# A change to a kernel

A Trainium2 kernel in Tile for eight cores. Each change is traced through the code before it is run; then its result is given, and at the end why.

## The inputs

From the reference program:

~~~python
D_MODEL = 2048
BATCH = 1
SEQ = 256
DEPTH = 2
CHUNK = 64
Q_BLOCK = 128
EPS = 1e-6
N_BRANCH = 3
BRANCH_WIDTH = D_MODEL // 2
A_NOPE = 128
A_ROPE = 64
A_V = 128
A_HEADS = BRANCH_WIDTH // A_V
A_Q_RANK = D_MODEL // 4
A_KV_RANK = D_MODEL // 8
A_ROPE_THETA = 10000.0
B_DK = 64
B_DV = 128
B_HEADS = BRANCH_WIDTH // B_DV
B_ROT = B_DK // 4
B_ROPE_THETA = 500000.0
C_DH = 128
C_HEADS = BRANCH_WIDTH // C_DH
C_LEFT_CHUNKS = 8
C_BAND = (C_LEFT_CHUNKS + 1) * CHUNK
C_REL_MAX = 128
C_N_REL = (CHUNK - 1) + C_REL_MAX + 1
IN_SPLITS = (A_Q_RANK, A_KV_RANK, A_ROPE, BRANCH_WIDTH,
             B_HEADS * 2 * B_DK, B_HEADS * 2 * B_DK, B_HEADS * B_DV, BRANCH_WIDTH,
             C_HEADS * C_DH, C_HEADS * C_DH, C_HEADS * C_DH, BRANCH_WIDTH,
             N_BRANCH * D_MODEL)
D_IN = sum(IN_SPLITS)
SPLIT_POINTS = tuple(int(v) for v in np.cumsum(IN_SPLITS)[:-1])
kernel_name = "hybrid_mla_diff_chunkband_block"
_drawn_inputs = setup_float32
def setup_float32(seed: int = 0) -> dict:
    key = jax.random.key(0)
    ks = jax.random.split(key, 18)
    def nrm(k, shape, scale):
        return jax.random.normal(k, shape, jnp.float32) * scale
    def gain(k, shape):
        return 1.0 + 0.02 * jax.random.normal(k, shape, jnp.float32)
    return {
        "x": nrm(ks[0], (BATCH, SEQ, D_MODEL), 1.0),
        "g_pre": gain(ks[1], (DEPTH, D_MODEL)),
        "w_in": nrm(ks[2], (DEPTH, D_MODEL, D_IN), D_MODEL ** -0.5),
        "a_g_cq": gain(ks[3], (DEPTH, A_Q_RANK)),
        "a_g_ckv": gain(ks[4], (DEPTH, A_KV_RANK)),
        "a_w_uq": nrm(ks[5], (DEPTH, A_Q_RANK, A_HEADS * (A_NOPE + A_ROPE)), A_Q_RANK ** -0.5),
        "a_w_ukv": nrm(ks[6], (DEPTH, A_KV_RANK, A_HEADS * (A_NOPE + A_V)), A_KV_RANK ** -0.5),
        "a_g_q": gain(ks[7], (DEPTH, A_NOPE + A_ROPE)),
        "a_g_k": gain(ks[8], (DEPTH, A_NOPE + A_ROPE)),
        "b_g_q": gain(ks[9], (DEPTH, B_DK)),
        "b_g_k": gain(ks[10], (DEPTH, B_DK)),
        "b_lam": nrm(ks[11], (DEPTH, 4, B_DK), 0.1),
        "b_g_sub": gain(ks[12], (DEPTH, B_DV)),
        "c_g_q": gain(ks[13], (DEPTH, C_DH)),
        "c_g_k": gain(ks[14], (DEPTH, C_DH)),
        "c_rel_bias": nrm(ks[15], (DEPTH, C_HEADS, C_N_REL), 0.2),
        "w_branch": nrm(ks[16], (DEPTH, N_BRANCH, BRANCH_WIDTH, D_MODEL), BRANCH_WIDTH ** -0.5),
        "w_out": nrm(ks[17], (DEPTH, D_MODEL, D_MODEL), D_MODEL ** -0.5),
    }
def setup_float32(seed=0):
    import zlib
    import numpy as np
    out = dict(_drawn_inputs(seed))
    spreads = {}
    factors = {'g_pre': 3.761,
     'a_g_cq': 8.0,
     'a_g_ckv': 8.0,
     'a_g_q': 8.0,
     'a_g_k': 8.0,
     'b_g_q': 7.198,
     'b_g_k': 6.957,
     'b_g_sub': 8.0,
     'c_g_q': 8.0,
     'c_g_k': 8.0,
     'c_rel_bias': 4.613}
    for name, (base, spread) in spreads.items():
        noise = np.random.default_rng([zlib.crc32(name.encode()), seed]).standard_normal(out[name].shape)
        drawn = base * np.exp(spread * noise) if base else spread * noise
        out[name] = jnp.asarray(drawn.astype(out[name].dtype))
    for name, factor in factors.items():
        out[name] = (out[name] * factor).astype(out[name].dtype)
    return out
def setup_inputs():
    return {k: jnp.asarray(v).astype(jnp.bfloat16) for k, v in setup_float32(0).items()}
~~~

## The kernel

This version passes the check below. Parts that the changes do not touch are left out, as marked.

~~~python
# ... lines 1 to 4 stand in the diff
from concourse import mybir
BF = mybir.dt.bfloat16
F32 = mybir.dt.float32
FR = mybir.dt.float32r
F16 = mybir.dt.float16
I32 = mybir.dt.int32
ALU = mybir.AluOpType
ACTF = mybir.ActivationFunctionType
AX = mybir.AxisListType
EPS = 1e-6
NEG = -1e30
GROUPS = [list(range(8))]
# ... lines 17 to 29 left out
def _constants():
    bf = ml_dtypes.bfloat16
    tf = np.zeros((2, 128, 528), np.float32)
    tb = np.zeros((2, 128, 256), np.float32)
    cb, sb = _rope_table(16, 500000.0)
# ... lines 35 to 57 left out
    ca, sa = _rope_table(64, 10000.0)
# ... lines 59 to 62 left out
    cc = np.zeros((128, 1664), np.float32)
# ... lines 64 to 81 left out
def kernel(tc, ins, outs):
    nc = tc.nc
    out = outs[0]
    V, S, T, G, SP = nc.vector, nc.scalar, nc.tensor, nc.gpsimd, nc.sync
    mm = T.matmul
    def mmx(*a, **k):
        return T.matmul(*a, skip_group_check=True, **k)
    tfn, tbn, cfn, ccn = _constants()
    tf_d = nc.inline_tensor(tfn, "tcon_f")
    tb_d = nc.inline_tensor(tbn, "tcon_b")
    cf_d = nc.inline_tensor(cfn, "ccon_f")
    cc_d = nc.inline_tensor(ccn, "ccon_b")
    rel_d = nc.dram_tensor("rel_ext", [4, 384], BF)
    with tc.sbuf_pool(name="const", bufs=1) as cp, tc.sbuf_pool(name="wts", bufs=1) as wp, \
            tc.sbuf_pool(name="work", bufs=1) as kp, tc.psum_pool(name="ps", bufs=1) as pp:
# ... lines 97 to 103 stand in the diff
        x = ins["x"]
        xn = []
        xv = x[0].rearrange("(t p) n -> p t n", p=128)
        ccb = cp.tile([128, 1664], BF, name="ccb")
        SP.dma_start(out=ccb[:, 0:128], in_=cc_d[:, 0:128])
        for c in range(2):
# ... lines 110 to 115 left out
        SP.dma_start(out=gp[0:32, :], in_=ins["g_pre"].rearrange("l (k p) -> (l k) p", p=128))
        tabs = cp.tile([4, 192], BF, name="tabs")
        SP.dma_start(out=tabs[:], in_=ins["c_rel_bias"].rearrange("l h n -> (l h) n"))
# ... lines 119 to 137 left out
        pid = SP.partition_id()
        par = SP.snap(pid & 1)
        half = SP.snap(pid >> 1)
        bc_off = SP.snap(par * 4096 + half * 256)
        ident, flip = ccb[:, 0:128], ccb[:, 128:256]
        maskf = ccb[:, 512:768]
        maskq, maskk = ccb[:, 768:1024], ccb[:, 1024:1280]
        selq, selk = ccb[:, 1280:1408], ccb[:, 1408:1536]
        rotA = ccb[:, 384:512]
        w_in = ins["w_in"]
        W = [{}, {}]
        wvs = [w_in[l].rearrange("(k p) n -> p k n", p=128) for l in range(2)]
        def load_l(l):
            d, wv = W[l], wvs[l]
            t = wp.tile([128, 16, 128], BF, name="wL")
            G.memset(t[:, :, 104:128], 0.0)
            SP.dma_start(out=t[:, :, 0:64], in_=wv[:, :, bass.ds(pid * 64, 64)])
            SP.dma_start(out=t[:, :, 64:96], in_=wv[:, :, bass.ds(pid * 32 + 512, 32)])
            SP.dma_start(out=t[:, :, 96:104], in_=wv[:, :, bass.ds(pid * 8 + 768, 8)])
            d["L"] = [t]
        def load_qk(l):
            d, wv = W[l], wvs[l]
            d["Q"], d["K"] = [], []
            for c in range(4):
                ks = slice(c * 4, c * 4 + 4)
                for nm, s in (("Q", 0), ("K", 1)):
# ... lines 164 to 177 stand in the diff
        def load_u(l):
            d = W[l]
            t = wp.tile([128, 4, 256], BF, name="wUQ")
            V.memset(t[:, :, 128:256], 0.0)
            tr = wp.tile([128, 4, 192], BF, name="wUQr")
            for t_ in range(4):
                SP.dma_start(out=tr[:, t_, :], in_=ins["a_w_uq"][l].rearrange("(r t p) n -> t r p n", r=8, t=4)[t_])
            d["UQc"] = (t, tr)
            d["UQ"] = t
            t = wp.tile([128, 2, 256], BF, name="wUKV")
            for t_ in range(2):
                SP.dma_start(out=t[:, t_, :], in_=ins["a_w_ukv"][l].rearrange("(r t p) n -> t r p n", r=8, t=2)[t_])
            d["UKV"] = t
        def copy_u(l):
            t, tr = W[l]["UQc"]
# ... lines 193 to 214 stand in the diff
            for n in (1, 2, 0):
                t = wp.tile([128, 8, 256], BF, name=f"wB{n}")
                SP.dma_start(out=t[:], in_=ins["w_branch"][l, n].rearrange("(k p) n -> p k n", p=128))
                d["BR"][n] = t
            d["O"] = []
# ... lines 220 to 223 left out
        load_l(0)
        for a_ in names[4:]:
            load_param(SP, *a_)
        SP.dma_start(out=rel_d[:, :], in_=ext[:])
        load_qk(0)
        hk = rel_d[0:1, :]
# ... lines 230 to 237 stand in the diff
        G.dma_start(out=vec[0:2, 0:64], in_=ins["a_g_cq"][:, bass.ds(gid * 64, 64)])
        G.dma_start(out=vec[0:2, 64:96], in_=ins["a_g_ckv"][:, bass.ds(gid * 32, 32)])
        G.dma_start(out=vec[30:32, :], in_=ins["g_pre"][1:2, bass.ds(gid * 256, 256)].rearrange("o (c p) -> (o c) p", p=128))
        for a_ in names[0:4]:
            load_param(G, *a_)
        G.dma_start(out=ccb[:, 128:1664], in_=cc_d[:, 128:1664])
        tff = cp.tile([128, 528], F32, name="tff")
        G.dma_start(out=tff[:], in_=tf_d[bass.ds(gpar, 1), :, :].rearrange("o p n -> p (o n)"))
        tbb = cp.tile([128, 256], BF, name="tbb")
        G.dma_start(out=tbb[:], in_=tb_d[bass.ds(gpar, 1), :, :].rearrange("o p n -> p (o n)"))
        lamb = wk([128, 512], BF, "t1", 6)
        G.dma_start(out=lamb[:], in_=ins["b_lam"].rearrange("l f d -> (l f d)").partition_broadcast(128))
        cff = cp.tile([128, 640], F32, name="cff")
        G.dma_start(out=cff[:], in_=cf_d[:, :])
        xs = wk([128, 2, 256], BF, "t1", 6)
        G.dma_start(out=xs[:], in_=xv[:, :, bass.ds(gid * 256, 256)])
# ... lines 254 to 257 left out
        m01 = [tff[:, 514:515], tff[:, 515:516]]
        alpha, qsc = tff[:, 516:517], tff[:, 517:518]
# ... lines 260 to 262 left out
        epst = cp.tile([128, 1], F32, name="epst")
# ... lines 264 to 266 left out
        xg = [cp.tile([128, 8, 256], F16, name=f"xg{c}") for c in range(2)]
        xlo = [cp.tile([128, 8, 256], F16, name=f"xlo{c}", tag=f"exA{c}") for c in range(2)]
        stG = cp.tile([128, 8, 2], F32, name="stG")
# ... lines 270 to 273 left out
        stat0 = cp.tile([128, 2, 4], F32, name="stat0")
# ... lines 275 to 277 left out
        for tb in range(2):
# ... lines 279 to 288 left out
        for tb in range(2):
# ... lines 290 to 309 left out
            o128 = cp.tile([128, 128], FR, name="o128")
# ... lines 311 to 313 left out
            ones64F = cp.tile([128, 128], FR, name="ones64F")
# ... lines 315 to 342 left out
            Fb = cp.tile([128, 4, 256], BF, name="Fb")
# ... lines 344 to 365 left out
                V.tensor_scalar(tmp[:, 0:1], gcol("cq", l), flagC, None, op0=ALU.mult)
                V.scalar_tensor_tensor(gg[:, 4:5], gcol("bq", l), flagB, tmp[:, 0:1], op0=ALU.mult, op1=ALU.add)
                V.tensor_scalar(tmp[:, 1:2], gcol("ck", l), flagC, None, op0=ALU.mult)
# ... lines 369 to 391 left out
            layer_tables(0)
        def bc2(ap, n=2):
            return ap.unsqueeze(1).to_broadcast([128, n, 256])
        def v2(t, n=256):
            return t.rearrange("p (a b) -> p a b", b=n)
# ... lines 397 to 404 stand in the diff
            def xk(r, cb):
                return xg[cb][:, r, :]
            def wc(lst, r, cb):
                kb = 2 * r + cb
                per = 16 // len(lst)
                return lst[kb // per][:, kb % per]
            pair = l == 0
            wdt, wtag = (F32, "f") if pair else (F16, "h")
            last = {}
            def split(src, tag, p=slice(0, 128), n=512, dt=F16, eng=None):
                hi = wk([128, n], dt, tag + "h", 1)
                S.copy(hi[p, :], src)
                lo = wk([128, n], dt, {"qA": "q0l", "kA": "q1l"}.get(tag, tag + "l"), 1)
                last["v"] = V.tensor_tensor(lo[p, :], src, hi[p, :], op=ALU.subtract)
# ... lines 419 to 438 stand in the diff
            with tc.collective(replica_groups=GROUPS, shared_outs=[t[:] for t in latG], sems=np_) as cc:
# ... lines 440 to 522 stand in the diff
                zc = wk([128, 512], F32, "fzc", 2)
                V.tensor_scalar(zc[:, 0:n * 256], z[:, 0:n * 256], -40.0, None, op0=ALU.max)
                S.activation(zc[:, 0:n * 256], zc[:, 0:n * 256], ACTF.Exp, scale=-1.0)
                S.activation(zc[:, 0:n * 256], zc[:, 0:n * 256], ACTF.Ln, bias=onet[:])
                if dst is not None:
                    S.activation(dst, zc[:, 0:n * 256], ACTF.Exp, scale=-1.0)
# ... lines 529 to 626 stand in the diff
                V.tensor_tensor(krs[:], latG[0][:, 6, :], latG[1][:, 6, :], op=ALU.add)
                V.tensor_copy(krf[:], krs[:])
                krs = krs[:]
# ... lines 630 to 703 stand in the diff
                return gB[h % 2][:, 2 * (h // 2) + (n - 1), :]
            with tc.collective(replica_groups=GROUPS, shared_outs=[yG[0][:], yG[1][:]], sems=2) as cc:
                ninc = []
                def project(n, cb):
                    psY = (acc if cb == 0 else sm)("psY")
# ... lines 709 to 714 left out
                for cb in range(2):
                    ta, tb_ = project(1, cb), project(2, cb)
                    V.tensor_tensor(ta[:], ta[:], tb_[:], op=ALU.add)
                    part.append(ta)
                for cb in range(2):
                    t = project(0, cb)
                    yl = wk([128, 256], F16, f"yl{cb}", 1)
                    V.tensor_tensor(yl[:], part[cb][:], t[:], op=ALU.add)
# ... lines 723 to 728 stand in the diff
                for cb in range(2):
                    for ob in range(2):
                        for r in range(8):
                            mm(psOut[ob][:, 0:256], w["O"][cb][:, r, ob * 128:ob * 128 + 128], yG[cb][:, r, :], start=cb == 0 and r == 0, stop=cb == 1 and r == 7)
                x1 = cp.tile([128, 2, 256], F32, name="x1")
                sqx = wk([128, 2, 256], BF, "t1", 6)
                stS = wk([128, 2], F32, "stS", 1)
                with tc.collective(replica_groups=GROUPS, shared_outs=[xg[0][:], xg[1][:], stG[:]], sems=3) as cc:
                    ninc = []
                    for ob in range(2):
# ... lines 739 to 742 left out
                        ninc.append(cc.remote_dma_broadcast_einops(xg[ob][:], xl[:], remote_sem=cc.sems[ob], repeat="R p f -> S p R f"))
# ... lines 744 to 747 left out
                    for tb in range(2):
                        for ob in range(2):
                            mm(pst1[:, tb:tb + 1], sqx[:, ob, tb * 128:tb * 128 + 128], ones1[:], start=ob == 0, stop=ob == 1)
                    S.copy(stS[:], pst1[:, 0:2])
                    n2 = cc.remote_dma_broadcast_einops(stG[:], stS[:], remote_sem=cc.sems[2], repeat="R p f -> S p R f")
# ... lines 753 to 761 stand in the diff
                    ninc = []
                    for tb in range(2):
                        psF = acc("psF")
                        ts = slice(tb * 128, tb * 128 + 128)
                        for cb in range(2):
# ... lines 767 to 772 left out
                        ninc.append(cc.remote_dma_broadcast_einops(og[tb][:], ol[:], remote_sem=cc.sems[tb], repeat="R p f -> S p R f"))
                    for tb in range(2):
                        cc.wait_inc(cc.sems[tb], ninc[tb], acquire=[og[tb][:]])
                for tb in range(2):
                    (SP if tb else S).dma_start(out=out[0, tb * 128:tb * 128 + 128, :].rearrange("p (r f) -> p r f", r=8), in_=og[tb][:])
~~~

## The check

Each version is built for the chip and then run in the instruction-level simulator with its race detector on. The run must end, and the outputs must be finite and agree with the reference within bounds. A version can fail by a data race, a semaphore race, a deadlock, NaN or inf, wrong values, a read of memory that it has not written, or a refusal by the build. The simulator fills memory that was never written with NaN and refuses most reads of bytes that still belong to an earlier tile. Tile gives a tile its slot at its first write; tiles of one tag take their slots in the order in which the code first writes them, while other ready work may be reordered; a deadlock over slots is found when the kernel is built.

## Change 1, to the kernel above

~~~diff
--- before.py
+++ after.py
@@ -1,4 +1,5 @@
 import math
+from collections import deque
 import ml_dtypes
 import numpy as np
 import concourse.bass as bass
@@ -97,7 +98,9 @@
         def acc(name):
             return pp.tile([128, 512], F32, name=name, tag="acc", bufs=4)
         def sm(name):
-            return pp.tile([128, 512], F32, name=name, tag="sm", bufs=4)
+            return pp.tile([128, 512], F32, name=name, tag="sm", bufs=3)
+        def ob_(name):
+            return pp.tile([128, 512], F32, name=name, tag="ob", bufs=1)
         def wk(shape, dt, tag, bufs, name=None):
             return kp.tile(shape, dt, name=name or tag, tag=tag, bufs=bufs)
         S.preload_act_table_set("natural_log_exp_and_others")
@@ -164,14 +167,20 @@
                     t = wp.tile([128, 4, 256], BF, name=f"w{nm}{c}")
                     SP.dma_start(out=t[:], in_=wv[:, ks, bass.ds(bc_off + (1856 + 1024 * s), 256)])
                     d[nm].append(t)
-        def load_vz(l):
+        def load_v(l, ts=None):
             d, wv = W[l], wvs[l]
-            d["V"], d["Z"] = [], []
-            for nm, s in (("V", 2), ("Z", 3)):
-                for c in range(2):
-                    t = wp.tile([128, 8, 256], BF, name=f"w{nm}{c}")
-                    SP.dma_start(out=t[:], in_=wv[:, c * 8:c * 8 + 8, bass.ds(bc_off + (1856 + 1024 * s), 256)])
-                    d[nm].append(t)
+            d["V"] = []
+            for c in range(2):
+                t = ts[c] if ts else wp.tile([128, 8, 256], BF, name=f"wV{c}")
+                SP.dma_start(out=t[:], in_=wv[:, c * 8:c * 8 + 8, bass.ds(bc_off + (1856 + 2048), 256)])
+                d["V"].append(t)
+        def load_z(l):
+            d, wv = W[l], wvs[l]
+            d["Z"] = []
+            for c in range(2):
+                t = wp.tile([128, 8, 256], BF, name=f"wZ{c}")
+                SP.dma_start(out=t[:], in_=wv[:, c * 8:c * 8 + 8, bass.ds(bc_off + (1856 + 3072), 256)])
+                d["Z"].append(t)
             t = wp.tile([128, 16, 128], BF, name="wAZ")
             SP.dma_start(out=t[:], in_=wv[:, :, bass.ds(pid * 128 + 832, 128)])
             d["AZ"] = t
@@ -193,22 +202,24 @@
             V.tensor_copy(t[:, :, 0:128], tr[:, :, 0:128])
             for t_ in range(4):
                 V.tensor_copy(t[:, t_, 128:256].rearrange("p (a b) -> p a b", b=16)[:, :, 0:8], tr[:, t_, 128:192].rearrange("p (a b) -> p a b", b=8))
-        def gate_load(l):
-            for nm, tg in (("wG0", "wG0"), ("wG1", "wG1")):
-                t = wp.tile([128, 16, 256], BF, name=nm + "n", tag=tg)
+        def late_load(l):
+            ts = []
+            for nm in ("wV0", "wV1", "wG00", "wG01", "wG10", "wG11"):
+                t = wp.tile([128, 8, 256], BF, name=nm + "n", tag=nm)
                 V.tensor_copy(t[:, 0, 0:1], stG[:, 0, 0:1])
-                load_g(l, (int(nm[2]),), t)
+                ts.append(t)
+            load_v(l, ts[0:2])
+            load_g(l, 0, ts[2:4])
+            load_g(l, 1, ts[4:6])
             with tc.issue_after(W[l]["Gd"].ins):
                 load_o(l)
-        def load_g(l, ns, t=None):
+        def load_g(l, n, ts=None):
             d, wv = W[l], wvs[l]
-            d.setdefault("G", {})
-            for n in ns:
-                if t is None or n != ns[0]:
-                    t = wp.tile([128, 16, 256], BF, name=f"wG{n}", tag=f"wG{n % 2}")
-                for c in range(2):
-                    d["Gd"] = SP.dma_start(out=t[:, c * 8:c * 8 + 8], in_=wv[:, c * 8:c * 8 + 8, bass.ds(pid * 256 + (10048 + 2048 * n), 256)])
-                d["G"][n] = t
+            d.setdefault("G", {})[n] = []
+            for c in range(2):
+                t = ts[c] if ts else wp.tile([128, 8, 256], BF, name=f"wG{n}{c}", tag=f"wG{n}{c}" if n < 2 else f"wV{c}")
+                d["Gd"] = SP.dma_start(out=t[:], in_=wv[:, c * 8:c * 8 + 8, bass.ds(pid * 256 + (10048 + 2048 * n), 256)])
+                d["G"][n].append(t)
         def load_o(l):
             d = W[l]
             d["BR"] = [None] * 3
@@ -230,8 +241,10 @@
         hb = wk([128, 4, 256], BF, "ft", 2)
         SP.dma_start(out=hb[:], in_=bass.AP(tensor=hk.tensor, offset=0, ap=[[1, 128], [384, 4], [1, 256]]))
         load_u(0)
-        load_vz(0)
-        load_g(0, (0, 1))
+        load_v(0)
+        load_z(0)
+        load_g(0, 0)
+        load_g(0, 1)
         load_o(0)
         gid = G.partition_id()
         gpar = G.snap(gid & 1)
@@ -397,8 +410,9 @@
         yG = [cp.tile([128, 8, 256], F16, name=f"yG{c}", tag=f"xn{c}") for c in range(2)]
         gB = [cp.tile([128, 8, 256], F16, name=f"gB{c}", tag=f"exA{c}") for c in range(2)]
         gA = cp.tile([128, 8, 256], F16, name="gA")
-        stsum = cp.tile([128, 2], F32, name="stsum0")
-        V.reduce_sum(stsum[:], stat0[:], axis=AX.X)
+        stsum_ = cp.tile([128, 2], F32, name="stsum0")
+        V.reduce_sum(stsum_[:], stat0[:], axis=AX.X)
+        stsum = lambda: stsum_
         for l in range(2):
             w, k = W[l], lyr[l]
             korder = [(r, cb) for r in range(8) for cb in range(2)] if l == 0 else [(r, cb) for cb in range(2) for r in range(8)]
@@ -419,20 +433,61 @@
                 return [hi, lo]
             def terms(a, b):
                 return [(a[0], b[0])] + ([(a[0], b[1]), (a[1], b[0])] if pair else [])
-            psL, psQ, psK = acc("psL"), acc("psQ"), acc("psK")
+            region = tc.manual_schedule(engines={mybir.EngineType.PE, mybir.EngineType.DVE, mybir.EngineType.Activation})
+            region.__enter__()
             xs_ = [xg, xlo] if pair else [xg]
             np_ = len(xs_)
-            for i, (r, cb) in enumerate(korder):
-                for m_, xx in enumerate(xs_):
-                    last_l = mm(psL[:, 0:256], w["L"][0][:, 2 * r + cb, :], xx[cb][:, r, :], start=i == 0 and m_ == 0, stop=i == 15 and m_ == np_ - 1)
+            todo = deque()
+            def fill(n):
+                for _ in range(min(n, len(todo))):
+                    todo.popleft()()
+            def proj(ps_, cols, wget, xx_list, f_first=True):
+                out_ = []
+                for i, (r, cb) in enumerate(korder):
+                    for m_, xx in enumerate(xx_list):
+                        f, e = i == 0 and m_ == 0, i == 15 and m_ == len(xx_list) - 1
+                        for j, (pc, wcol) in enumerate(cols):
+                            def go(r=r, cb=cb, xx=xx, f=f, e=e, j=j, pc=pc, wcol=wcol):
+                                mmx(ps_()[:, pc:pc + 256], wget(r, cb)[:, wcol:wcol + 128], xx[cb][:, r, :], start=f and j == 0, stop=e)
+                            out_.append(go)
+                return out_
+            def lazy(alloc, name):
+                box = []
+                def get():
+                    if not box:
+                        box.append(alloc(name))
+                    return box[0]
+                return get
+            two = [(0, 0), (256, 128)]
+            psL, psQ, psK, psV = lazy(acc, "psL"), lazy(acc, "psQ"), lazy(acc, "psK"), lazy(acc, "psV")
+            psZ, psAZ = lazy(acc, "psZ"), lazy(acc, "psAZ")
+            gL = proj(psL, [(0, 0)], lambda r, cb: w["L"][0][:, 2 * r + cb, :], xs_)
+            gQ = proj(psQ, two, lambda r, cb: wc(w["Q"], r, cb), xs_)
+            gK = proj(psK, two, lambda r, cb: wc(w["K"], r, cb), xs_)
+            gZ = proj(psZ, two, lambda r, cb: wc(w["Z"], r, cb), [xg])
+            gAZ = proj(psAZ, [(0, 0)], lambda r, cb: w["AZ"][:, 2 * r + cb, :], [xg])
+            gV = []
+            for tb in range(2):
+                for i, (r, cb) in enumerate(korder):
+                    def go(tb=tb, i=i, r=r, cb=cb):
+                        mm(psV()[:, tb * 256:tb * 256 + 256], xk(r, cb)[:, tb * 128:tb * 128 + 128], wc(w["V"], r, cb), start=i == 0, stop=i == 15)
+                    gV.append(go)
+            psG = [lazy(acc, f"psG{n}") for n in range(3)]
+            gG = [proj(psG[n], two, lambda r, cb, n=n: wc(w["G"][n], r, cb), [xg]) for n in range(3)]
+            if l == 0:
+                todo.extend(gL + gQ)
+                fill(32 + 24)
+            else:
+                todo.extend(gL[0:8] + gQ[0:16] + gL[8:16] + gQ[16:32])
+                fill(8 + 16 + 8 + 6)
             sqL = wk([128, 256], FR, "t1", 6)
-            S.activation(sqL[:], psL[:, 0:256], ACTF.Square)
+            S.activation(sqL[:], psL()[:, 0:256], ACTF.Square)
             psSt = sm("psSt")
             mm(psSt[:, 0:256], selS[:], sqL[:], start=True, stop=True)
             stl = wk([128, 256], F32, "t1", 6)
             S.copy(stl[:], psSt[:, 0:256])
             latf = wk([128, 256], F32, "t1", 6) if pair else wk([128, 256], F16, "lat1", 1)
-            V.scalar_tensor_tensor(latf[:], psL[:, 0:256], k["glat"], stl[:], op0=ALU.mult, op1=ALU.add)
+            V.scalar_tensor_tensor(latf[:], psL()[:, 0:256], k["glat"], stl[:], op0=ALU.mult, op1=ALU.add)
             lsnd = split(latf[:], "lt", n=256, dt=BF) if pair else [latf]
             ldt = BF if pair else F16
             latG = [cp.tile([128, 7, 256], ldt, name=f"latG{l}{i}", tag=f"latG{i}") for i in range(np_)]
@@ -440,83 +495,86 @@
                 ninc = [cc.remote_dma_broadcast_einops(latG[i][:], lsnd[i][0:112, :], remote_sem=cc.sems[i], repeat="R (t p) f -> S (R p) t f", sizes={"t": 7, "p": 16}) for i in range(np_)]
                 for i in range(np_):
                     cc.wait_inc(cc.sems[i], ninc[i], acquire=[latG[i][:]])
-            with tc.issue_after(last_l.ins):
-                for i, (r, cb) in enumerate(korder):
-                    for m_, xx in enumerate(xs_):
-                        f, e = i == 0 and m_ == 0, i == 15 and m_ == np_ - 1
-                        for p_, lst in ((psQ, w["Q"]), (psK, w["K"])):
-                            for j in range(2):
-                                mmx(p_[:, j * 256:j * 256 + 256], wc(lst, r, cb)[:, j * 128:j * 128 + 128], xx[cb][:, r, :], start=f and j == 0, stop=e)
-            if l == 0:
-                load_l(1)
-                load_qk(1)
             st4 = wk([128, 4], F32, "st4", 1)
             w2 = wk([128, 2], F32, "w2", 1)
-            V.tensor_scalar(w2[:], stsum[:], 1.0 / 2048, EPS, op0=ALU.mult, op1=ALU.add)
+            V.tensor_scalar(w2[:], stsum()[:], 1.0 / 2048, EPS, op0=ALU.mult, op1=ALU.add)
             V.tensor_tensor(w2[:], w2[:], sc2[:], op=ALU.mult)
             V.tensor_scalar(st4[:, 2:4], w2[:], EPS, None, op0=ALU.mult)
             lnx = wk([128, 2], F32, "lnx", 1)
             S.activation(lnx[:], w2[:], ACTF.Ln)
             S.activation(st4[:, 0:2], lnx[:], ACTF.Exp, scale=-0.5)
             dg = wk([128, 4, 128], FR, "sq", 2)
-            psS = sm("psS")
             for i in range(4):
                 V.tensor_scalar(dg[:, i, :], identf, st4[:, i:i + 1], None, op0=ALU.mult)
+            fill(len(todo))
+            psS = sm("psS")
             mm(psS[:], onesF[:], dg[:].rearrange("p a b -> p (a b)"), start=True, stop=True)
             sxb = wk([128, 512], F32, "sxb", 1)
             S.copy(sxb[:], psS[:])
             rstdB, epsxB = sxb[:, 0:256], sxb[:, 256:512]
             epsxE = wk([128, 256], F32, "epsxE", 1)
-            V.tensor_scalar(epsxE[:], epsxB, EPS, None, op0=ALU.mult)
-            def qknorm(psq, ct, rt, which):
+            def qk1(psq, ct):
                 u = wk([128, 512], FR, "u", 2)
                 S.copy(u[:], psq[:])
                 sq = wk([128, 512], FR, "sq", 2)
                 S.activation(sq[:], psq[:], ACTF.Square)
+                t1 = wk([128, 512 if pair else 1024], wdt, "ft", 2)[:, 0:512]
+                V.tensor_tensor(v2(t1), v2(psq[:]), bc2(ct[:]), op=ALU.mult)
+                return u, sq, t1
+            def qk2(u, sq, rt):
                 pss = sm("pss")
                 mm(pss[:], onesbcF[:], sq[:], start=True, stop=True)
                 psr = sm("psr")
                 mm(psr[:], rt[:], u[:], start=True, stop=True)
+                return pss, psr
+            def qk3(pss, psr, t1):
                 v = wk([128, 512], F32, "fv", 2)
                 V.tensor_tensor(v2(v[:]), v2(pss[:]), bc2(epsxB), op=ALU.add)
                 S.activation(v[:], v[:], ACTF.Ln)
                 S.activation(v[:], v[:], ACTF.Exp, scale=-0.5)
-                t1 = wk([128, 512 if pair else 1024], wdt, "ft", 2)[:, 0:512]
-                V.tensor_tensor(v2(t1), v2(psq[:]), bc2(ct[:]), op=ALU.mult)
                 t2 = wk([128, 512 if pair else 1024], wdt, "ft2", 1)[:, 0:512]
                 V.tensor_tensor(v2(t2), v2(psr[:]), bc2(sinb), op=ALU.mult)
                 V.tensor_tensor(t1, t1, t2, op=ALU.add)
-                if which == "k":
-                    if pair:
-                        V.tensor_tensor(t1, t1, v[:], op=ALU.mult)
-                        return split(t1, "kt")
-                    kt = wk([128, 512], F16, "kth", 1)
-                    last["v"] = V.tensor_tensor(kt[:], t1, v[:], op=ALU.mult)
-                    return [kt]
-                res = []
                 if pair:
                     V.tensor_tensor(t1, t1, v[:], op=ALU.mult)
-                for i in range(2):
-                    q = wk([128, 512], F16, f"q{i}h", 1)
-                    if pair:
-                        S.activation(q[:], t1, ACTF.Copy, scale=m01[i])
-                        ql = wk([128, 512], F16, f"q{i}l", 1)
-                        V.scalar_tensor_tensor(ql[:], t1, m01[i], q[:], op0=ALU.mult, op1=ALU.subtract)
-                        res.append([q, ql])
-                    else:
-                        V.scalar_tensor_tensor(q[:], t1, m01[i], v[:], op0=ALU.mult, op1=ALU.mult)
-                        res.append([q])
-                return res
-            qT = qknorm(psQ, k["cq"], k["rq"], "q")
-            kT = qknorm(psK, k["ck"], k["rk"], "k")
-            kT_last = last["v"]
-            psV = acc("psV")
-            for tb in range(2):
-                for i, (r, cb) in enumerate(korder):
-                    mm(psV[:, tb * 256:tb * 256 + 256], xk(r, cb)[:, tb * 128:tb * 128 + 128], wc(w["V"], r, cb), start=i == 0, stop=i == 15)
+                return v
+            uq_, sqq, t1q = qk1(psQ(), k["cq"])
+            V.tensor_scalar(epsxE[:], epsxB, EPS, None, op0=ALU.mult)
+            todo.extend(gK)
+            fill(10)
+            pss, psr = qk2(uq_, sqq, k["rq"])
+            vq = qk3(pss, psr, t1q)
+            qT = []
+            for i in range(2):
+                q = wk([128, 512], F16, f"q{i}h", 1)
+                if pair:
+                    S.activation(q[:], t1q, ACTF.Copy, scale=m01[i])
+                    ql = wk([128, 512], F16, f"q{i}l", 1)
+                    V.scalar_tensor_tensor(ql[:], t1q, m01[i], q[:], op0=ALU.mult, op1=ALU.subtract)
+                    qT.append([q, ql])
+                else:
+                    V.scalar_tensor_tensor(q[:], t1q, m01[i], vq[:], op0=ALU.mult, op1=ALU.mult)
+                    qT.append([q])
+            fill(len(todo))
+            if l == 0:
+                load_l(1)
+                load_qk(1)
+            uk_, sqk, t1k = qk1(psK(), k["ck"])
+            todo.extend(gV)
+            fill(10)
+            pss, psr = qk2(uk_, sqk, k["rk"])
+            vk = qk3(pss, psr, t1k)
+            if pair:
+                kT = split(t1k, "kt")
+            else:
+                kt = wk([128, 512], F16, "kth", 1)
+                V.tensor_tensor(kt[:], t1k, vk[:], op=ALU.mult)
+                kT = [kt]
+            fill(len(todo))
             vt = wk([128, 2, 256], F16, "vt", 1)
             for tb in range(2):
-                S.activation(vt[:, tb, :], psV[:, tb * 256:tb * 256 + 256], ACTF.Copy, scale=st4[:, tb:tb + 1])
+                S.activation(vt[:, tb, :], psV()[:, tb * 256:tb * 256 + 256], ACTF.Copy, scale=st4[:, tb:tb + 1])
+            load_g(l, 2)
             def sigm(ps_, n, dst):
                 z = wk([128, 512], F32, "ft", 2)
                 V.tensor_tensor(v2(z[:, 0:n * 256]), v2(ps_[:, 0:n * 256]), bc2(rstdB, n), op=ALU.mult)
@@ -529,98 +587,146 @@
                     return None
                 S.activation(zc[:, 0:n * 256], zc[:, 0:n * 256], ACTF.Exp, scale=-1.0)
                 return z, zc
-            psZ = acc("psZ")
-            for j in range(2):
-                for i, (r, cb) in enumerate(korder):
-                    mm(psZ[:, j * 256:j * 256 + 256], wc(w["Z"], r, cb)[:, j * 128:j * 128 + 128], xk(r, cb), start=i == 0, stop=i == 15)
-            z, zc = sigm(psZ, 2, None)
-            zbc = wk([128, 512], F32, "zbc", 1)
-            V.tensor_tensor(zbc[:], z[:], zc[:], op=ALU.mult)
-            def softmax(psc, nk, n, cf_, tagn):
+            def smax1(psc, nk, n):
                 nm_ = wk([128, 2], F32, "nm", 4)
                 V.reduce_max(nm_[:, 0:n], psc[:, 0:n * nk].rearrange("p (a b) -> p a b", b=nk), axis=AX.X, negate=True)
                 su = wk([128, 2], F32, "su", 4)
-                ps_, dgs = [], []
+                ps_ = []
                 for i in range(n):
-                    p_ = wk([128, 256], F16, f"P{i}", 3)
+                    p_ = wk([128, 256], F16, f"P{i}", 4)
                     S.activation(p_[:, 0:nk], psc[:, i * nk:(i + 1) * nk], ACTF.Exp, bias=nm_[:, i:i + 1], accum_out=su[:, i:i + 1])
                     ps_.append(p_)
+                return ps_, su
+            def smax2(su, n, cf_):
                 rc = wk([128, 2], F32, "rc", 4)
                 V.reciprocal(rc[:, 0:n], su[:, 0:n])
                 if cf_ is not None:
                     V.tensor_tensor(rc[:, 0:n], rc[:, 0:n], cf_[:, 0:n], op=ALU.mult)
+                dgs = []
                 for i in range(n):
-                    d_ = wk([128, 128], F16, f"D{i}", 3)
+                    d_ = wk([128, 128], F16, f"D{i}", 4)
                     V.tensor_scalar(d_[:], ident, rc[:, i:i + 1], None, op0=ALU.mult)
                     dgs.append(d_)
-                return ps_, dgs
-            def attend(P, D, n, vv, po):
+                return dgs
+            def transp(P, D, n):
                 pst = sm("pst")
                 for s_, (kb, qb) in enumerate(((0, 0), (0, 1), (1, 1))):
                     for i in range(n):
                         mm(pst[:, s_ * 128:s_ * 128 + 128], P[qb][i][:, kb * 128:kb * 128 + 128], D[qb][i][:], start=i == 0, stop=i == n - 1)
                 pT = wk([128, 384], F16, "pT", 2)
                 S.copy(pT[:], pst[:, 0:384])
+                return pT
+            def attend(pT, vv, po):
                 mmx(po, vv(0), pT[:, 0:256], start=True, stop=False)
                 mmx(po[:, 128:256], vv(1), pT[:, 256:384], start=False, stop=True)
-            psO = sm("psO")
-            for j in range(2):
-                P, D = [], []
+            def scores(j, qb):
+                nk = 128 * (qb + 1)
+                psc = sm("psc")
+                for i in range(2):
+                    for m_, (qq, kk_) in enumerate(terms(qT[i], kT)):
+                        mm(psc[:, i * nk:(i + 1) * nk], qq[:, j * 256 + qb * 128:j * 256 + qb * 128 + 128], kk_[:, j * 256:j * 256 + nk], start=m_ == 0, stop=False)
+                    mm(psc[:, i * nk:(i + 1) * nk], flip, Fb[:, 2 * l + j, 256 - nk:256], start=False, stop=True)
+                return psc
+            todo.extend(gZ)
+            fill(len(todo))
+            P, D = [[], []], [[], []]
+            def head(j, between):
+                pc = [scores(j, 0), scores(j, 1)]
+                between()
+                sus = []
                 for qb in range(2):
-                    nk = 128 * (qb + 1)
-                    psc = sm("psc")
-                    for i in range(2):
-                        for m_, (qq, kk_) in enumerate(terms(qT[i], kT)):
-                            mm(psc[:, i * nk:(i + 1) * nk], qq[:, j * 256 + qb * 128:j * 256 + qb * 128 + 128], kk_[:, j * 256:j * 256 + nk], start=m_ == 0, stop=False)
-                        mm(psc[:, i * nk:(i + 1) * nk], flip, Fb[:, 2 * l + j, 256 - nk:256], start=False, stop=True)
-                    p_, d_ = softmax(psc, nk, 2, coef[l], f"{j}{qb}")
-                    P.append(p_)
-                    D.append(d_)
-                attend(P, D, 2, lambda tb, j=j: vt[:, tb, j * 128:j * 128 + 128], psO[:, j * 256:j * 256 + 256])
-            sq = wk([128, 512], FR, "sq", 2)
-            S.activation(sq[:], psO[:], ACTF.Square)
-            pss = sm("pss")
-            mm(pss[:], o128[:], sq[:], start=True, stop=True)
-            v = wk([128, 512], F32, "fv", 2)
-            S.activation(v[:], pss[:], ACTF.Ln, bias=epst[:])
-            S.activation(v[:], v[:], ACTF.Exp, scale=alpha)
-            V.tensor_tensor(v[:], v[:], zbc[:], op=ALU.mult)
-            brBC = wk([128, 2, 256], F16, "brBC", 1)
-            V.scalar_tensor_tensor(brBC[:].rearrange("p a b -> p (a b)"), psO[:], k["gsub"], v[:], op0=ALU.mult, op1=ALU.mult)
-            with tc.issue_after(kT_last.ins):
-                copy_u(l)
-            psm = sm("psm")
+                    p_, su = smax1(pc[qb], 128 * (qb + 1), 2)
+                    P[j].append(p_)
+                    sus.append(su)
+                for qb in range(2):
+                    D[j].append(smax2(sus[qb], 2, coef[l]))
+            todo.extend(gAZ)
+            head(0, lambda: fill(16))
+            z_bc, zc_bc = sigm(psZ(), 2, None)
+            head(1, lambda: None)
+            zbc = wk([128, 512], F32, "zbc", 1)
+            V.tensor_tensor(zbc[:], z_bc[:], zc_bc[:], op=ALU.mult)
+            if l == 0:
+                load_z(1)
+            copy_u(l)
+            psqA, pskA = lazy(acc, "psqA"), lazy(acc, "pskA")
+            psm, psva, psk2 = lazy(sm, "psm"), lazy(sm, "psva"), lazy(ob_, "psk2")
+            gU = []
+            for h_ in range(2):
+                for m_ in range(4 * np_):
+                    def go(h_=h_, m_=m_, i=m_ // 4, t_=m_ % 4):
+                        mm(psqA()[:, h_ * 256:h_ * 256 + 256], w["UQ"][:, t_, h_ * 128:h_ * 128 + 128], latG[i][:, t_, :], start=m_ == 0, stop=m_ == 4 * np_ - 1)
+                    gU.append(go)
+            for m_ in range(2 * np_):
+                def go(m_=m_, i=m_ // 2, t_=m_ % 2):
+                    mm(pskA()[:, 0:256], w["UKV"][:, t_, 0:128], latG[i][:, 4 + t_, :], start=m_ == 0, stop=m_ == 2 * np_ - 1)
+                gU.append(go)
+            for fn in gU:
+                fn()
+            pT0 = transp(P[0], D[0], 2)
+            todo.extend(gG[0])
+            fill(4)
             for i in range(np_):
-                mm(psm[:, 0:256], selq, latG[i][:, 6, :], start=i == 0, stop=i == np_ - 1)
+                mm(psm()[:, 0:256], selq, latG[i][:, 6, :], start=i == 0, stop=i == np_ - 1)
             for i in range(np_):
-                mm(psm[:, 256:512], selk, latG[i][:, 6, :], start=i == 0, stop=i == np_ - 1)
-            epl = wk([128, 512], F32, "epl", 1)
-            V.scalar_tensor_tensor(v2(epl[:]), v2(psm[:]), EPS, bc2(epsxE[:]), op0=ALU.mult, op1=ALU.add)
-            psk2 = sm("psk2")
+                mm(psm()[:, 256:512], selk, latG[i][:, 6, :], start=i == 0, stop=i == np_ - 1)
             for tb in range(2):
                 for i in range(np_):
-                    mm(psk2[:, tb:tb + 1], latG[i][:, 6, tb * 128:tb * 128 + 128], selk[:, 0:1], start=i == 0, stop=i == np_ - 1)
+                    mm(psk2()[:, tb:tb + 1], latG[i][:, 6, tb * 128:tb * 128 + 128], selk[:, 0:1], start=i == 0, stop=i == np_ - 1)
+            epl = wk([128, 512], F32, "epl", 1)
+            V.scalar_tensor_tensor(v2(epl[:]), v2(psm()[:]), EPS, bc2(epsxE[:]), op0=ALU.mult, op1=ALU.add)
             skv = wk([128, 2], F32, "skv", 1)
-            V.tensor_tensor(skv[:], psk2[:, 0:2], st4[:, 2:4], op=ALU.add)
+            V.tensor_tensor(skv[:], psk2()[:, 0:2], st4[:, 2:4], op=ALU.add)
+            pT1 = transp(P[1], D[1], 2)
+            psO = ob_("psO")
+            attend(pT0, lambda tb: vt[:, tb, 0:128], psO[:, 0:256])
+            fill(5)
+            attend(pT1, lambda tb: vt[:, tb, 128:256], psO[:, 256:512])
+            sqo = wk([128, 512], FR, "sq", 2)
+            S.activation(sqo[:], psO[:], ACTF.Square)
             S.activation(skv[:], skv[:], ACTF.Ln)
             S.activation(skv[:], skv[:], ACTF.Exp, scale=-0.5)
-            psva = sm("psva")
             for tb in range(2):
                 for m_ in range(2 * np_):
                     i, t_ = m_ // 2, m_ % 2
-                    mm(psva[:, tb * 128:tb * 128 + 128], latG[i][:, 4 + t_, tb * 128:tb * 128 + 128], w["UKV"][:, t_, 128:256], start=m_ == 0, stop=m_ == 2 * np_ - 1)
-            va = wk([128, 2, 128], F16, "va", 1)
-            for tb in range(2):
-                S.activation(va[:, tb, :], psva[:, tb * 128:tb * 128 + 128], ACTF.Copy, scale=skv[:, tb:tb + 1])
-            psq = sm("psq")
-            for h_ in range(2):
-                for m_ in range(4 * np_):
-                    i, t_ = m_ // 4, m_ % 4
-                    mm(psq[:, h_ * 256:h_ * 256 + 256], w["UQ"][:, t_, h_ * 128:h_ * 128 + 128], latG[i][:, t_, :], start=m_ == 0, stop=m_ == 4 * np_ - 1)
-            psk = sm("psk")
-            for m_ in range(2 * np_):
-                i, t_ = m_ // 2, m_ % 2
-                mm(psk[:, 0:256], w["UKV"][:, t_, 0:128], latG[i][:, 4 + t_, :], start=m_ == 0, stop=m_ == 2 * np_ - 1)
+                    mm(psva()[:, tb * 128:tb * 128 + 128], latG[i][:, 4 + t_, tb * 128:tb * 128 + 128], w["UKV"][:, t_, 128:256], start=m_ == 0, stop=m_ == 2 * np_ - 1)
+            psso = sm("psso")
+            mm(psso[:], o128[:], sqo[:], start=True, stop=True)
+            if l == 0:
+                load_u(1)
+            def an1(psn, rope_src, ct):
+                sq = wk([128, 512], FR, "sq", 2)
+                S.activation(sq[:, 0:256], psn, ACTF.Square)
+                S.activation(sq[:, 256:512], rope_src, ACTF.Square)
+                t1 = wk([128, 512], F32, "ft", 2)
+                V.tensor_tensor(t1[:, 256:512], rope_src, ct[:], op=ALU.mult)
+                return sq, t1
+            def an2(sq, rt, rope_f):
+                pss = sm("pss")
+                mm(pss[:, 0:256], o128[:], sq[:, 0:256], start=True, stop=True)
+                mm(pss[:, 256:512], ones64F[:], sq[:, 256:512], start=True, stop=True)
+                psr = sm("psr")
+                mm(psr[:, 0:256], rt[:], rope_f, start=True, stop=True)
+                return pss, psr
+            def an3(pss, psr, t1, epsr):
+                v = wk([128, 512], F32, "fv", 2)
+                if epsr[0] is epsr[1]:
+                    V.tensor_tensor(v2(v[:]), v2(pss[:]), bc2(epsr[0]), op=ALU.add)
+                else:
+                    V.tensor_tensor(v[:, 0:256], pss[:, 0:256], epsr[0], op=ALU.add)
+                    V.tensor_tensor(v[:, 256:512], pss[:, 256:512], epsr[1], op=ALU.add)
+                S.activation(v[:], v[:], ACTF.Ln)
+                S.activation(v[:], v[:], ACTF.Exp, scale=-0.5)
+                t2 = wk([128, 512], F32, "ft2", 1)
+                V.tensor_tensor(t2[:, 0:256], psr[:, 0:256], sinA, op=ALU.mult)
+                V.tensor_tensor(t1[:, 256:512], t1[:, 256:512], t2[:, 0:256], op=ALU.add)
+                return v
+            def an4(psn, gn, v, t1, tag):
+                o = t1 if pair else wk([128, 512], F16, tag + "h", 1)
+                V.scalar_tensor_tensor(o[:, 0:256], psn, gn, v[:, 0:256], op0=ALU.mult, op1=ALU.mult)
+                V.tensor_tensor(o[:, 256:512], t1[:, 256:512], v[:, 256:512], op=ALU.mult)
+                return split(o[:], tag) if pair else [o]
+            sinA = cff[:, 384:640]
             krf = wk([128, 256], FR, "t1", 6)
             if pair:
                 krs = wk([128, 256], F32, "t1", 6)
@@ -630,74 +736,74 @@
             else:
                 V.tensor_copy(krf[:], latG[0][:, 6, :])
                 krs = latG[0][:, 6, :]
-            def anorm(psn, rope_src, ro, rope_f, gn, ct, rt, epsr, tag):
-                sq = wk([128, 512], FR, "sq", 2)
-                S.activation(sq[:, 0:256], psn, ACTF.Square)
-                S.activation(sq[:, 256:512], rope_src, ACTF.Square)
-                pss = sm("pss")
-                mm(pss[:, 0:256], o128[:], sq[:, 0:256], start=True, stop=True)
-                mm(pss[:, 256:512], ones64F[:], sq[:, 256:512], start=True, stop=True)
-                psr = sm("psr")
-                mm(psr[:, 0:256], rt[:], rope_f, start=True, stop=True)
-                v = wk([128, 512], F32, "fv", 2)
-                V.tensor_tensor(v[:, 0:256], pss[:, 0:256], epsr[0], op=ALU.add)
-                V.tensor_tensor(v[:, 256:512], pss[:, 256:512], epsr[1], op=ALU.add)
-                S.activation(v[:], v[:], ACTF.Ln)
-                S.activation(v[:], v[:], ACTF.Exp, scale=-0.5)
-                t1 = wk([128, 512], F32, "ft", 2)
-                V.tensor_tensor(t1[:, 256:512], rope_src, ct[:], op=ALU.mult)
-                t2 = wk([128, 512], F32, "ft2", 1)
-                V.tensor_tensor(t2[:, 0:256], psr[:, 0:256], sinA, op=ALU.mult)
-                V.tensor_tensor(t1[:, 256:512], t1[:, 256:512], t2[:, 0:256], op=ALU.add)
-                o = t1 if pair else wk([128, 512], F16, tag + "h", 1)
-                V.scalar_tensor_tensor(o[:, 0:256], psn, gn, v[:, 0:256], op0=ALU.mult, op1=ALU.mult)
-                V.tensor_tensor(o[:, 256:512], t1[:, 256:512], v[:, 256:512], op=ALU.mult)
-                return split(o[:], tag) if pair else [o]
-            sinA = cff[:, 384:640]
             ur = wk([128, 512], FR, "u", 2)
-            S.copy(ur[:, 0:256], psq[:, 256:512])
-            qA = anorm(psq[:, 0:256], psq[:, 256:512], None, ur[:, 0:256], k["gaq"], k["caq"], k["raq"], (epl[:, 0:256], epl[:, 0:256]), "qA")
-            kA = anorm(psk[:, 0:256], krs, None, krf[:], k["gak"], k["cak"], k["rak"], (epl[:, 256:512], epsxB), "kA")
-            psZ = acc("psAZ")
-            for i, (r, cb) in enumerate(korder):
-                mm(psZ[:, 0:256], w["AZ"][:, 2 * r + cb, :], xk(r, cb), start=i == 0, stop=i == 15)
-            z, zc = sigm(psZ, 1, None)
+            S.copy(ur[:, 0:256], psqA()[:, 256:512])
+            sa, ta = an1(psqA()[:, 0:256], psqA()[:, 256:512], k["caq"])
+            vo = wk([128, 512], F32, "fv", 2)
+            S.activation(vo[:], psso[:], ACTF.Ln, bias=epst[:])
+            S.activation(vo[:], vo[:], ACTF.Exp, scale=alpha)
+            fill(4)
+            pssa, psra = an2(sa, k["raq"], ur[:, 0:256])
+            V.tensor_tensor(vo[:], vo[:], zbc[:], op=ALU.mult)
+            brBC = wk([128, 2, 256], F16, "brBC", 1)
+            V.scalar_tensor_tensor(brBC[:].rearrange("p a b -> p (a b)"), psO[:], k["gsub"], vo[:], op0=ALU.mult, op1=ALU.mult)
+            cc_br = tc.collective(replica_groups=GROUPS, shared_outs=[gB[0][:], gB[1][:], gA[:]], sems=3)
+            cc = cc_br.__enter__()
+            ninc = [cc.remote_dma_broadcast_einops(gB[i][:], brBC[:, i, :], remote_sem=cc.sems[i], repeat="R p f -> S p R f") for i in range(2)]
+            el = epl[:, 0:256]
+            va_ = an3(pssa, psra, ta, (el, el))
+            sk_, tk_ = an1(pskA()[:, 0:256], krs, k["cak"])
+            fill(6)
+            pssk, psrk = an2(sk_, k["rak"], krf[:])
+            qA = an4(psqA()[:, 0:256], k["gaq"], va_, ta, "qA")
+            vk_ = an3(pssk, psrk, tk_, (epl[:, 256:512], epsxB))
+            kA = an4(pskA()[:, 0:256], k["gak"], vk_, tk_, "kA")
+            va = wk([128, 2, 128], F16, "va", 1)
+            for tb in range(2):
+                S.activation(va[:, tb, :], psva()[:, tb * 128:tb * 128 + 128], ACTF.Copy, scale=skv[:, tb:tb + 1])
+            z_a, zc_a = sigm(psAZ(), 1, None)
             za = wk([128, 256], F32, "za", 1)
-            V.tensor_tensor(za[:], z[:, 0:256], zc[:, 0:256], op=ALU.mult)
-            if l == 0:
-                load_vz(1)
-                load_u(1)
-            P, D = [], []
+            V.tensor_tensor(za[:], z_a[:, 0:256], zc_a[:, 0:256], op=ALU.mult)
+            fill(len(todo))
+            todo.extend(gG[1])
+            fill(14 if pair else 6)
+            pcA = []
             for qb in range(2):
                 nk = 128 * (qb + 1)
-                psc = sm("psc")
+                psc = sm("pscA")
                 for m_, (qq, kk_) in enumerate(terms(qA, kA)):
                     for o_ in (0, 256):
                         mm(psc[:, 0:nk], qq[:, o_ + qb * 128:o_ + qb * 128 + 128], kk_[:, o_:o_ + nk], start=m_ == 0 and o_ == 0, stop=False)
                 mm(psc[:, 0:nk], maskq[:, qb * 128:qb * 128 + 128], maskk[:, 0:nk], start=False, stop=True)
-                p_, d_ = softmax(psc, nk, 1, None, f"a{qb}")
-                P.append(p_)
-                D.append(d_)
-            psOA = sm("psOA")
-            attend(P, D, 1, lambda tb: va[:, tb, :], psOA[:, 0:256])
+                pcA.append(psc)
+            PA, DA, sus = [], [], []
+            for qb in range(2):
+                p_, su = smax1(pcA[qb], 128 * (qb + 1), 1)
+                PA.append(p_)
+                sus.append(su)
+            for qb in range(2):
+                DA.append(smax2(sus[qb], 1, None))
+            gates = [None] * 3
+            def gate(n):
+                gt = wk([128, 512], F16, f"gt{n}", 1)
+                sigm(psG[n](), 2, gt[:])
+                gates[n] = gt
+            fill(14)
+            pTA = transp(PA, DA, 1)
+            fill(len(todo))
+            todo.extend(gG[2])
+            psOA = ob_("psOA")
+            attend(pTA, lambda tb: va[:, tb, :], psOA[:, 0:256])
             brA = wk([128, 256], F16, "brA", 1)
             V.tensor_tensor(brA[:], psOA[:, 0:256], za[:], op=ALU.mult)
-            gates = []
-            for n in range(3):
-                psG = acc("psG")
-                for cb2 in range(2):
-                    for i, (r, cb) in enumerate(korder):
-                        mm(psG[:, cb2 * 256:cb2 * 256 + 256], w["G"][n][:, 2 * r + cb, cb2 * 128:cb2 * 128 + 128], xk(r, cb), start=i == 0, stop=i == 15)
-                gt = wk([128, 512], F16, f"gt{n}", 1)
-                sigm(psG, 2, gt[:])
-                gates.append(gt)
-                if n == 0:
-                    load_g(l, (2,))
-            with tc.collective(replica_groups=GROUPS, shared_outs=[gB[0][:], gB[1][:], gA[:]], sems=3) as cc:
-                ninc = [cc.remote_dma_broadcast_einops(gg_[:], src_, remote_sem=cc.sems[i], repeat="R p f -> S p R f")
-                        for i, (gg_, src_) in enumerate(((gB[0], brBC[:, 0, :]), (gB[1], brBC[:, 1, :]), (gA, brA[:])))]
-                for i, gg_ in enumerate((gB[0], gB[1], gA)):
-                    cc.wait_inc(cc.sems[i], ninc[i], acquire=[gg_[:]])
+            ninc.append(cc.remote_dma_broadcast_einops(gA[:], brA[:], remote_sem=cc.sems[2], repeat="R p f -> S p R f"))
+            for i, gg_ in enumerate((gB[0], gB[1], gA)):
+                cc.wait_inc(cc.sems[i], ninc[i], acquire=[gg_[:]])
+            cc_br.__exit__(None, None, None)
+            gate(0)
+            gate(1)
+            fill(len(todo))
+            gate(2)
             def bact(n, h):
                 if n == 0:
                     return gA[:, h, :]
@@ -723,6 +829,7 @@
                     ninc.append(cc.remote_dma_broadcast_einops(yG[cb][:], yl[:], remote_sem=cc.sems[cb], repeat="R p f -> S p R f"))
                 for cb in range(2):
                     cc.wait_inc(cc.sems[cb], ninc[cb], acquire=[yG[cb][:]])
+            region.__exit__(None, None, None)
             if l == 0:
                 layer_tables(1)
                 psOut = [acc("psOut0"), acc("psOut1")]
@@ -753,9 +860,11 @@
                     for ob in range(2):
                         cc.wait_inc(cc.sems[ob], ninc[ob], acquire=[xg[ob][:]])
                     cc.wait_inc(cc.sems[2], n2, acquire=[stG[:]])
-                gate_load(1)
-                stsum = cp.tile([128, 2], F32, name="stsum1")
-                V.reduce_sum(stsum[:], stG[:].rearrange("p r t -> p t r"), axis=AX.X)
+                late_load(1)
+                def stsum():
+                    t = cp.tile([128, 2], F32, name="stsum1")
+                    V.reduce_sum(t[:], stG[:].rearrange("p r t -> p t r"), axis=AX.X)
+                    return t
             else:
                 og = [cp.tile([128, 8, 256], BF, name=f"og{c}", tag=f"exA{c}") for c in range(2)]
                 with tc.collective(replica_groups=GROUPS, shared_outs=[og[0][:], og[1][:]], sems=2) as cc:
~~~

### Trace

1. Inventory, in diff order.
   - Import: `deque`.
   - PSUM tags: `sm` goes from 4 buffers to 3, and a new tag `ob` has 1.
   - Loaders: `load_vz` splits into `load_v` and `load_z`. `gate_load` becomes `late_load` on tags wV0, wV1, wG00, wG01, wG10, wG11. `load_g` makes two half tiles per gate, and gate 2 goes on tags wV0/wV1.
   - Startup calls follow these names; `stsum` becomes a callable.
   - Layer body: `tc.manual_schedule` over PE, DVE and Activation; matmuls become closures in `todo`, emitted by `fill`; PSUM tiles are lazy.
   - qknorm, softmax, attend and anorm are cut into stages. P and D tags get 4 buffers. The branch collective is entered by hand and gA is sent later.
   - The region closes after the yG collective. `late_load(1)` follows the xg collective.

2. PSUM space. Tag acc has 4 banks, sm 3, ob 1: 8 banks of 2 KiB, which is all of PSUM. The pool `ps` fills exactly.

3. Half gate tiles. `t = ts[c] if ts else wp.tile([128, 8, 256]...)` holds k blocks 8c to 8c+7. `wc` has per = 16 // 2 = 8, so kb = 2r+cb picks `lst[kb // 8][:, kb % 8]`. For (0,0): tile 0, row 0. For (4,0): kb 8, tile 1, row 0. For (7,1): kb 15, tile 1, row 7. The column base `pid * 256 + (10048 + 2048 * n)` is unchanged. Bytes: four 4 KiB tiles replace two of 8 KiB. V's base 1856+2048 and Z's 1856+3072 equal the old s=2 and s=3.

4. Do the closures capture stale values? `go` binds r, cb, xx, f, e, j, pc and wcol as defaults; the gate lambda binds `n=n`. `w` is read late, but `todo` is empty before `l` moves on: `fill(len(todo))` stands before `gate(2)`. `w["G"][2]` is read only when gG[2] runs, after `load_g(l, 2)`. The names resolve in time.

5. Accumulation flags. psQ's first closure is j=0 with start=True; the Trainium skill's PSUM page says that first_mm clears the whole bank's bits over the written quadrants. The j=1 half then has start=False and overwrites on clear bits; later trips add in both halves. In layer 0, m_=1 has f false and adds xlo. The last trip i=15 gives stop. psZ and psG follow the same pattern. psV is different: its half tb=1 starts with start=True after half 0 has all 16 terms, so only bits are lost and nothing more is added there. In psO the second `attend` also clears bits after the first half is complete.

6. Counts of `fill`. Layer 0: gL has 32, gQ 64; `fill(32 + 24)` finishes L before sqL, and the rest of Q comes before `qk1(psQ())`. Layer 1: gL 16, gQ 32; 8+16+8+6 = 38 finishes L with 6 of Q's second half, leaving 10. gK and gV are each drained by `fill(len(todo))`. gZ is drained before the heads; gAZ has 16 entries and `fill(16)` takes all. gG[0] has 32: 4+5+4+6 = 19, the other 13 at the `fill(len(todo))` after `za`. gG[1]: 14 or 6, then 14, then the rest. gG[2] is drained before `gate(2)`. No bank is read half done.

7. Can the fixed order deadlock on acc? First writes up to the last gate: psL, psQ, psK, psV, psZ, psAZ, psqA, pskA, psG0, psG1, psG2. The fifth, psZ, needs psL, last read by latf. psAZ needs psQ, last read in qk1. psqA needs psK, read in its qk1; pskA needs psV, read by vt. psG0 needs psZ, whose reader `sigm(psZ(), 2, None)` stands after head(0), well before. psG1's first write follows `sigm(psAZ(), 1, None)` and both an4 reads. psG2 comes with pskA's and psAZ's slots free. Every old reader is written before the new first write.

8. The same for sm with 3. psSt and psS are read at once. The pss/psr pairs are read in qk3 before the next pair. Head 0 takes two psc; head 1's two come after head 0's smax1. transp(P[0]), psm and transp(P[1]) are each read by S.copy or epl. Then psva stays live until `va`, and psso until vo's Ln, which stands before `an2(sa...)`. So an2 finds two free slots beside psva. The K pair needs pssa and psra gone, and `va_ = an3(pssa, ...)` precedes it. psva is released before pscA. Three slots suffice here.

9. Tag ob. psk2 is read by skv before psO's first matmul. psO's last reader is brBC, ahead of `psOA`. psOA's reader brA precedes layer 1's psk2. This closes in program order.

10. SBUF tags.
   - ft (2): hb at startup, then in each layer t1q, t1k, z_bc, ta, tk_, z_a and the z of the three gates. When tk_ is written, ta is live and z_bc was consumed by `zbc`; z_a follows both an4 calls.
   - fv (2): vo ends at brBC before va_; va_ ends at the qA an4 before vk_.
   - sq (2): dg, sqq, sqk, sqo, sa, sk_; sk_ needs sqo, read by the psso matmul earlier.
   - P/D (4): heads use four, and PA's two come after both transp calls.
   - q0l and q1l: rewritten by the qA and kA splits after all `scores` matmuls.
   Growth from P and D is two times 512 B plus two times 256 B, 1536 B per partition; the total cannot be formed.

11. Weight reuse. wV's next tile is written by `load_g(l, 2)` after gV is drained. `load_z(1)` stands after gZ and gAZ. `load_u(1)` stands after gU and the psva matmuls, the last UKV reads; its `V.memset` waits only on earlier PE work, and wUQr on copy_u. `load_qk(1)` follows gK. `late_load` first writes each tile with a one-column copy from stG, then DMAs cover all of `t[:]`. Tile orders that overwrite. Its old readers, the gate matmuls, are emitted.

12. Collectives. The latG sends still pair sem i with wait i. In the branch collective `ninc` gets entries 0 and 1, then gA's entry on sems[2], and the loop over gB[0], gB[1], gA waits on 0, 1, 2. gB shares exA with xlo, whose last readers are gK. Between enter and exit stand compute instructions only, and no other collective opens. gA's send needs brA, which needs none of this collective's results. `bact` is called after all three waits. No cycle across cores appears.

13. New operands. `bc2(epsr[0])` takes the identity branch only for `el`, one object passed twice. That add has one PSUM input, v2(pss). `mm(psk2()[:, tb:tb + 1]...)` is the old operand in another tag. `stsum()` is called once per layer; layer 1's reduce reads stG after its wait. `sinA` is set before an3 runs. `last_l` and `kT_last` have no printed reader left.

14. Left open: lines 279 to 391 and 739 to 747 may use `sm`; whether any of them holds four such tiles at once cannot be seen. Lines 709 to 714 are also left out.

15. Weighing. No printed line breaks slot order, flags, counts or semaphore pairing. The riskiest new access is the an2 pair for A in a three-slot sm tag with psva held; `S.activation(vo[:], psso[:], ACTF.Ln, bias=epst[:])` ahead of it closes that. Remaining risk is a slot deadlock in unseen sm uses, or space. The forecast is a pass.

Verdict before the run: it passes the check (chance of passing: 77 in 100).

### Result

The version passed the check.

## Why change 1 passed

A near version deadlocked:

~~~text
concourse.bass_interp.DeadlockException: Deadlock detected!
Tile ctaq1_1322 (needed by I-1323, InstTensorScalarPtr from kernel.py::399) is waiting for a slot of tag 'ctaq' of pool 'const' (bufs=1); all of that tag's slots are held by ctaq0_413.
Tile ctak1_1324 (needed by I-1325, InstTensorScalarPtr from kernel.py::399) is waiting for a slot of tag 'ctak' of pool 'const' (bufs=1); all of that tag's slots are held by ctak0_415.
Tile rtaq1_1330 (needed by I-1331, InstTensorScalarPtr from kernel.py::403) is waiting for a slot of tag 'rtaq' of pool 'const' (bufs=1); all of that tag's slots are held by rtaq0_421.
[cut]
~~~

From that version to this one:

~~~diff
--- before.py
+++ after.py
@@ -594,5 +594,5 @@
                 ps_ = []
                 for i in range(n):
-                    p_ = wk([128, 256], F16, f"P{i}", 3)
+                    p_ = wk([128, 256], F16, f"P{i}", 4)
                     S.activation(p_[:, 0:nk], psc[:, i * nk:(i + 1) * nk], ACTF.Exp, bias=nm_[:, i:i + 1], accum_out=su[:, i:i + 1])
                     ps_.append(p_)
@@ -605,5 +605,5 @@
                 dgs = []
                 for i in range(n):
-                    d_ = wk([128, 128], F16, f"D{i}", 3)
+                    d_ = wk([128, 128], F16, f"D{i}", 4)
                     V.tensor_scalar(d_[:], ident, rc[:, i:i + 1], None, op0=ALU.mult)
                     dgs.append(d_)
~~~

The tightest place is the set of `P{i}` and `D{i}` tiles held across both heads. `head(0, ...)` and `head(1, ...)` each write two tiles of tag `P0`, two of `P1`, two of `D0` and two of `D1`. The first reader of any of them is `transp(P[0], D[0], 2)`, so four per tag are live. `wk([128, 256], F16, f"P{i}", 4)` and `wk([128, 128], F16, f"D{i}", 4)` hold exactly that.

With 3, the activation that writes the fourth `P0` waits for `transp(P[0], ...)`. The second `smax2` of `head(1, ...)` on DVE needs that activation's `su`, and the fourth `D0` would wait for the same transp. `copy_u(l)` stands behind them on DVE. On PE the `gU` matmuls read `w["UQ"]`, which `copy_u` writes, and transp stands behind `gU`. `tc.manual_schedule` keeps that order, so the circle closes.

The printed message names only `ctaq1`, `ctak1` and `rtaq1`, waiting on layer 0's tables. Those tables' readers (`an1`, `an2`) lie behind the stuck point, so these are likely consequences; the P/D pair is not in the printed part. Only these two counts differ, and 4 passes. The message shows that a new tile waits while old tiles hold all slots of its tag; that a slot is freed only after all accesses to its tile is how Tile releases tiles, and the message does not print it. P alone or D alone at 3: not run.

The trace in hindsight. The forecast was right. Step 10 decided it: "heads use four, and PA's two come after both transp calls"; two heads times two blocks is four per tag, and 1024 + 512 = 1536 B of growth recounts. It did not follow the circle through `copy_u` and `gU` that makes a third slot too few. Recounted: 56 of 96 and 38 of 48 matmuls in the opening fills, 19 + 13 for `gG[0]`, and the acc and sm slot orders. Step 14 left omitted lines open, and step 10 left the space total open; the pass settles both for the build. The chip is not run.

To carry over. When a fixed-order region splits a softmax into stages and batches several heads before the first transpose, count the tiles of each tag written before their first reader. Then follow whether that reader's engine waits, through other work such as a weight copy, on the engine that needs the next slot.
